# A change to a kernel

A Trainium2 kernel in raw Bass. Each change is traced through the code before it is run; then its result is given, and at the end why.

## The inputs

From the reference program:

~~~python
D_MODEL = 1024
BATCH = 1
SEQ = 256
DEPTH = 1
DEC_BATCH = 8
DEC_SEQ = 4
PAST_LEN = 1024
PAGE_SIZE = 128
MIX_W = D_MODEL
POOL_W = MIX_W // 2
POOL_WINDOWS = (2, 4, 8, 16)
N_POOL_GROUPS = 4
POOL_GW = POOL_W // N_POOL_GROUPS
POOL_STATE = 15
ATT_W = MIX_W - POOL_W
HEAD_DIM = 128
N_HEADS = ATT_W // HEAD_DIM
IDX_HEADS = 8
IDX_DIM = 64
TOPK_MAX = 256
ROPE_THETA = 10000.0
Q_BLOCK = 128
N_KEYS = 128
N_EXPERTS = N_KEYS * N_KEYS
PEER_HEADS = 8
PEER_TOPK = 16
PEER_QDIM = 256
PEER_HALF = PEER_QDIM // 2
PEER_BLOCK = 128
EPS = 1e-6
SPLIT_SIZES = (POOL_W, N_HEADS * HEAD_DIM, HEAD_DIM, HEAD_DIM, IDX_HEADS * IDX_DIM, IDX_DIM, IDX_HEADS)
IN_W = POOL_W + N_HEADS * HEAD_DIM + 2 * HEAD_DIM + IDX_HEADS * IDX_DIM + IDX_DIM + IDX_HEADS
kernel_name = "hybrid_pool_dsa_peer_step"
_drawn_inputs = setup_inputs
def setup_inputs(seed: int = 0) -> dict:
    key = jax.random.key(seed)
    ks = jax.random.split(key, 24)
    f32 = jnp.float32
    n_pages = PAST_LEN // PAGE_SIZE
    n_used = DEC_BATCH * n_pages
    n_pool = (n_used * 5 + 3) // 4
    nrm = lambda k, shape, s: jax.random.normal(k, shape, f32) * s
    perm = jax.random.permutation(ks[0], n_pool)[:n_used]
    return {
        "x_prompt": nrm(ks[1], (BATCH, SEQ, D_MODEL), 1.0),
        "x_sample": nrm(ks[2], (DEC_BATCH, DEC_SEQ, D_MODEL), 1.0),
        "cache_k": nrm(ks[3], (DEPTH, n_pool, PAGE_SIZE, HEAD_DIM), 1.0),
        "cache_v": nrm(ks[4], (DEPTH, n_pool, PAGE_SIZE, HEAD_DIM), 1.0),
        "cache_ik": nrm(ks[5], (DEPTH, n_pool, PAGE_SIZE, IDX_DIM), 1.0),
        "state_pool": nrm(ks[6], (DEPTH, DEC_BATCH, POOL_STATE, POOL_W), 1.0),
        "page_table": perm.reshape(DEC_BATCH, n_pages).astype(jnp.int32),
        "norm1_g": 1.0 + nrm(ks[7], (DEPTH, D_MODEL), 0.02),
        "w_in": nrm(ks[8], (DEPTH, D_MODEL, IN_W), D_MODEL ** -0.5),
        "q_norm_g": 1.0 + nrm(ks[9], (DEPTH, HEAD_DIM), 0.02),
        "k_norm_g": 1.0 + nrm(ks[10], (DEPTH, HEAD_DIM), 0.02),
        "w_pool": nrm(ks[11], (DEPTH, N_POOL_GROUPS, POOL_GW, POOL_GW), POOL_GW ** -0.5),
        "pool_scale": 1.0 + nrm(ks[12], (DEPTH, POOL_W), 0.1),
        "w_o": nrm(ks[13], (DEPTH, MIX_W, D_MODEL), MIX_W ** -0.5),
        "norm2_g": 1.0 + nrm(ks[14], (DEPTH, D_MODEL), 0.02),
        "w_pq": nrm(ks[15], (DEPTH, D_MODEL, PEER_HEADS * PEER_QDIM), D_MODEL ** -0.5),
        "sub_keys": nrm(ks[16], (DEPTH, PEER_HEADS, 2, N_KEYS, PEER_HALF), PEER_HALF ** -0.5),
        "expert_u": nrm(ks[17], (DEPTH, N_EXPERTS, D_MODEL), D_MODEL ** -0.5),
        "expert_v": nrm(ks[18], (DEPTH, N_EXPERTS, D_MODEL), 0.35),
    }
def setup_inputs(seed=0):
    import zlib
    import numpy as np
    out = dict(_drawn_inputs(seed))
    spreads = {}
    factors = {'q_norm_g': 5.968, 'norm2_g': 2.8}
    for name, (base, spread) in spreads.items():
        noise = np.random.default_rng([zlib.crc32(name.encode()), seed]).standard_normal(out[name].shape)
        drawn = base * np.exp(spread * noise) if base else spread * noise
        out[name] = __import__('jax').numpy.asarray(drawn.astype(out[name].dtype))
    for name, factor in factors.items():
        out[name] = (out[name] * factor).astype(out[name].dtype)
    return out
~~~

## The kernel

This version passes the check below. Parts that the changes do not touch are left out, as marked.

~~~python
from contextlib import ExitStack
import numpy as np
import concourse.bass as bass
from concourse import mybir
ALU = mybir.AluOpType
ACT = mybir.ActivationFunctionType
AX = mybir.AxisListType.X
F32 = mybir.dt.float32
F32R = mybir.dt.float32r
BF16 = mybir.dt.bfloat16
I32 = mybir.dt.int32
U32 = mybir.dt.uint32
P = 128
# ... lines 14 to 17 left out
TAKEN = -3e38
WINDOWS = (2, 4, 8, 16)
def shape_constants(SEQ, DB, DS, PAST, NH, HD, IH, ID, NST):
    NT = SEQ + DB * DS
    pos = np.concatenate([np.arange(SEQ), np.tile(PAST + np.arange(DS), DB)]).astype(np.float32)
# ... lines 23 to 68 left out
def hybrid_kernel(nc, x_t, cache_kt, cache_v, cache_ikt, state_pool, page_table, gain_cols, head_gains,
# ... lines 70 to 73 left out
    DB, NPG = page_table.shape
    SEQ = k_prompt.shape[2]
    DS = k_sample.shape[2]
    D = x_t.shape[0] * x_t.shape[1]
    HD, PAGE = cache_kt.shape[2:]
    ID = cache_ikt.shape[2]
    NPOOL = cache_kt.shape[1]
    PAST = NPG * PAGE
    NST, PW = state_pool.shape[2:]
    NG = w_pool.shape[1]
    NH = (D - PW) // HD
# ... lines 85 to 87 left out
    ZQ = IN_W // 4
    IH = (IN_W - PW - NH * HD - 2 * HD - ID) // (ID + 1)
    TK = 16
    KC = D // P
    NS = DB * DS
    NT = SEQ + NS
    TILES = ((0, P), (P, P), (SEQ, NS))
    KEYS = PAST + DS
    KSEL_P = min(256, SEQ // 4)
    KSEL_S = min(256, KEYS // 4)
# ... lines 98 to 105 left out
    assert SEQ == 2 * P and NS == 32 and D == 8 * P and PAGE == P and HD == P and NK == P and NG == 4
    assert DS == 4 and DB == 8 and IH == 8 and ID == 64 and NH == 4 and RH == 8 and NPG == 8
    ctx = ExitStack()
    psum = ctx.enter_context(nc.psum_tensor("psum", [P, 8, BANK], F32))
# ... lines 110 to 118 left out
    def take(name, shape, dt=F32):
        n = (int(np.prod(shape[1:])) * (2 if dt == BF16 else 4) + 31) // 32 * 8
        t = at(name, cur[0], shape, dt)
        cur[0] += n
        return t
# ... lines 124 to 138 left out
    kT = take("kT", [P, DB, PAST])
    ikT = at("ikT", F0, [ID, DB, PAST])
# ... lines 141 to 175 left out
    q_hi_c = at("q_hi_c", W0, [P, 3, KC, P], F32R)
    prob_p = take("prob_p", [P, NH, SEQ])
    sr_s = at("sr_s", cur[0], [P, 4, NK])
    h_rows = at("h_rows", cur[0], [NS, D])
# ... lines 180 to 196 left out
    cur[0] = F0 + NK * NT
    hT = at("hT", cur[0], [P, KC, NT])
    cat_lo = at("cat_lo", cur[0], [P, KC, SEQ], F32R)
    cat_p = at("cat_p", cur[0], [P, NG, SEQ])
    cur[0] += KC * NT
    sq = at("sq", cur[0], [P, KC, NT])
    log_s = at("log_s", cur[0], [P, 2, KEYS])
    QK = PAST // 4
    QW = QK + 1
    SEL = cur[0]
    score4 = at("score4", D0 + NG * NT, [P, QW])
    above4 = at("above4", D0, [P, QW])
    equal4 = at("equal4", D0 + 264, [P, QW])
    rank4 = at("rank4", D0 + 528, [P, QK])
    rel_s = take("rel_s", [P, 2, 4, QW])
    work4 = at("work4", SEL, [P, QW])
    sorted4 = at("sorted4", SEL + 264, [P, QK])
    other2 = at("other2", SEL + 520, [2 * NS, QK])
    pairs2 = [at(f"pairs2_{i}", SEL + 776 + 256 * i, [2 * NS, QK]) for i in range(2)]
    cur[0] += 8
    q_hi_ab = take("q_hi_ab", [P, 2, KC, P], F32R)
    qkT = take("qkT", [P, NH + 1, NT])
# ... lines 219 to 224 stand in the diff
    iq_s = take("iq_s", [64, DB, IH, DS])
    q_ring = at("q_ring", cur[0], [P, 2, SEQ])
    fold = take("fold", [P, 2, P])
    fold_iw = take("fold_iw", [NS, 2, P])
    pnewT = take("pnewT", [NS, 2, P])
    rstd_a = take("rstd_a", [P, NT])
    rstd_b = take("rstd_b", [P, NT])
    ik_new = take("ik_new", [64, NS])
    w_fold = take("w_fold", [P, 2, NS])
    pnew = take("pnew", [P, 2, NS])
    assert cur[0] <= F0 + NK * NT + 10 * D
    cur[0] = F0 + NK * NT + 10 * D
    rope_tmp = take("rope_tmp", [P, 4, (NH + 1) * HD // 2])
    head_sq = take("head_sq", [P, NH + 1, HD])
    idx_tmp = take("idx_tmp", [P, 4, (IH + 1) * ID // 2])
    gain5 = take("gain5", [P, NH + 1, HD])
    rope = take("rope", [P, 3, HD + ID])
    cat_s = at("cat_s", F0 + NK * NT + 10 * D + 4352, [P, KC, NS])
    iota = take("iota", [P, P])
    assert cur[0] <= F0 + NK * NT + 10 * D + 2 * KC * NT
    cur[0] = F0 + NK * NT + 10 * D + 2 * KC * NT
    pages = take("pages", [1, DB * NPG], I32)
# ... lines 247 to 249 left out
    ones = take("ones", [P, P])
# ... lines 251 to 272 left out
    raw_more = at("raw_more", cur[0] + 2 * D, [P, 2, KC, P])
    lo_more = at("lo_more", cur[0] + 2 * D, [P, 2, KC, P], F32R)
    i_pair = at("i_pair", cur[0], [P, 2, NB, 2, NU], F32R)
    rows_in = take("rows_in", [P, 2, D])
    w_high = at("w_high", cur[0] + D, [P, SEQ], F32R)
    w_ratio = at("w_ratio", cur[0] + D + SEQ, [P, SEQ])
    w_floor = at("w_floor", cur[0] + D + 2 * SEQ, [P, SEQ])
    cur[0] += 2 * D
# ... lines 281 to 288 left out
    H0 = cur[0]
    h_split = take("h_split", [P, KC, 2, SEQ], F32R)
    u_low = take("u_low", [P, 2, SEQ])
    cur[0] = H0
    x_res = take("x_res", [P, KC, NT])
    h_wide = take("h_wide", [P, D])
    y_acc = take("y_acc", [P, D])
    y_out = at("y_out", F0, [P, 2, D])
    assert cur[0] <= H0 + 2 * KC * SEQ + 2 * SEQ
    fab_ps = psum[:, 0, P:P + 2 * RH * TK].rearrange("p (c n) -> p c n", c=2)
    iota_ps = psum[:, 0, 0:P]
    top_ps = psum[:, 0, 3 * P:3 * P + 3 * RH].rearrange("p (t h) -> p t h", t=3)
    sum_ps = psum[:, 0, 3 * P + 3 * RH:3 * P + 6 * RH].rearrange("p (t h) -> p t h", t=3)
    sib_ps = psum[:, 1, 0:RSLOTS * TK].rearrange("p (r a) -> p r a", a=TK)
    fab_int = psum[:, 1, RSLOTS * TK:RSLOTS * TK + 2 * RH * TK].bitcast(U32).rearrange("p (c n) -> p c n", c=2)
    x1_save = nc.dram_tensor("x1_save", [P, KC, NT], F32, kind="Internal").ap()
    h_save = nc.dram_tensor("h_save", [NS, D], F32, kind="Internal").ap()
    S = Named(nc, ctx)
    w_slice_in = [ctx.enter_context(nc.semaphore(f"w_slice_in{i}")) for i in range(SLICES)]
    row_in = [ctx.enter_context(nc.semaphore(f"row_in{i}")) for i in range(2)]
    v_more_in = [ctx.enter_context(nc.semaphore(f"v_more_in{i}")) for i in range(2)]
# ... lines 310 to 317 stand in the diff
        return q_hi_ab[:, q] if q < 2 else q_hi_c[:, (q - 2) % 3]
    def q_low(r):
        return q_lo[:, (KC + r) % SLICES]
    def bc(ap, axis, n):
        a = ap.unsqueeze(axis)
        shape = list(a.shape)
        shape[axis] = n
        return a.to_broadcast(shape)
    FRONT = 16
    SPAN = (P, SEQ)
    W_IK = (28, 16, 20)
    K_SP = 44
    V_SP = 24
    V_OVER = 3 * NPG
    K_POOL = DB * NPG - K_SP
    UNITS = ((0, 2), (0, 3), (0, 1), (1, 2), (1, 3), (1, 1), (0, 0), (1, 0))
    CHUNKS = (0, 2, 4, 6, 1, 3, 5, 7)
    EXP_AT = 32
    SLOT_BANKS = (7, 6, 1)
    SLOTS_AT = 44
    G_AT = 48
# ... lines 339 to 390 left out
    def rs_copy(act, copy, q4):
        act.wait_ge(S["rs_psum"], 4 * q4 + 4)
        for t in range(2):
            a = copy(sr[:, t, 4 * q4:4 * q4 + 4, :].rearrange("p a b -> p (a b)"), psum[:, 4 + t, :])
        a.then_inc(S["rs_copied"], 1)
    with nc.Block() as block:
        @block.sync
        def _(sp):
# ... lines 399 to 409 left out
            def load_slice(q):
                old = q - SLICES
                if old >= Q_SAMPLE:
                    sp.wait_ge(S["rq_s_psum"], (old - Q_SAMPLE) // 4 + 1)
                elif old >= Q_PQ:
                    sp.wait_ge(S["rq_psum"], old - Q_PQ + 1)
                elif old >= 4:
                    sp.wait_ge(S["wo_psum"], 2 * (old - 4) + 2)
                elif old >= 0:
                    sp.wait_ge(S["wo_half"], old + 1)
                src = w_o_half[q] if q < Q_PQ else w_pq_cols[(q - Q_PQ) % RSLOTS]
                sp.dma_start(w_slice[:, q % SLICES], src).then_inc(w_slice_in[q % SLICES], 16)
# ... lines 422 to 428 left out
            for q in range(0, EARLY):
                load_slice(q)
# ... lines 431 to 433 left out
            for q in range(EARLY, 4):
                load_slice(q)
            def v_loads(i, n):
                page_loads(sp, DB * NPG - V_SP + i, cache_v, v_cache[:].rearrange("p b n d -> p (b n d)"), HD,
                           S["v_in_sp"], n)
            k_loads(24, K_SP - 24)
            load_slice(4)
            sp.wait_ge(S["log_p_psum"], 2)
            v_loads(0, 4)
            for i in range(1, 4):
                load_slice(4 + i)
                v_loads(4 * i, 4)
            for q in range(8, 12):
                load_slice(q)
            v_loads(16, V_SP - 16)
            sp.wait_ge(S["zp_copied"], 8)
            sp.wait_ge(S["rope_done"], 3)
            sp.wait_ge(S["idx_rope_done"], 3)
            for outs, col, w in ((( k_prompt, k_sample), O_K, HD), ((v_prompt, v_sample), O_V, HD),
                                 ((ik_prompt, ik_sample), O_IK, ID)):
                for t, (t0, n) in enumerate(TILES):
# ... lines 455 to 465 stand in the diff
                sp.dma_start(w_o_sb[:, i].rearrange("p a k j -> p (a k) j"), w_o_half[i]).then_inc(S["w_o_in"], 16)
            for q in range(22, Q_SAMPLE):
                load_slice(q)
            def load_u(row, slot):
                sp.dma_start(w_raw[:, slot], expert_ut[bass.ds(row, 1)].rearrange("a p c j -> p (a c) j")
                             ).then_inc(w_in_ring[slot], 16)
            def load_v(v):
                r = v % V_RING
                if v >= V_RING:
                    sp.wait_ge(S["prod_done"], NU + v - V_RING + 1)
                elif r < RING:
# ... lines 477 to 484 stand in the diff
            for n in range(FRONT):
                sp.wait_ge(S["prod_done"], n + 1)
                load_u(n + RING, n % RING)
                if n % 4 == 1 and n < 12:
                    q = Q_SAMPLE + SLICES * (n // 4 + 1)
                    for i in range(SLICES):
                        load_slice(q + i)
                if n == 8:
                    sp.wait_ge(S["rows_copied"], 2)
                    sp.dma_start(h_save, h_rows[:]).then_inc(S["h_saved"], 16)
                if n == 11:
                    sp.dma_start(x1_save, xT[:]).then_inc(S["x1_saved"], 16)
            with sp.Fori(FRONT // RING + 1, G_AT // RING) as m:
                for s in range(RING):
                    sp.wait_ge(S["prod_done"], RING * m + (s - RING + 1))
                    load_u(RING * m + s, s)
            for n in range(G_AT, NU):
                sp.wait_ge(S["prod_done"], n - RING + 1)
                load_u(n, n % RING)
            for v in range(NU):
                load_v(v)
# ... lines 506 to 523 left out
        def _(pe):
# ... lines 525 to 527 left out
            def token_ssq():
                pe.wait_ge(S["ones_set"], 1)
                pe.wait_ge(S["sq_summed"], 1)
                for t in range(2):
                    pe.matmul(psum[:, 4, 4 * t:4 * t + 4], sq[:, 0, t * P:(t + 1) * P], ones[:, 0:4], start=True,
                              stop=True, skip_group_check=True)
                for j in range(4):
                    mm = pe.matmul(psum[32 * j:32 * j + 32, 4, 8:12], sq[:, 0, SEQ:NT], ones[:, 0:4], start=True,
# ... lines 536 to 565 left out
            def scores_s(g, q, keys, new, banks):
                for lo, w, bank in ((0, BANK, banks[0]), (BANK, BANK, banks[1]), (PAST, DS, banks[2])):
                    for j in range(4):
                        k = new(4 * g + j) if lo == PAST else keys(4 * g + j)[:, lo:lo + w]
# ... lines 570 to 574 left out
            pe.wait_ge(S["rstd_half"], 1)
# ... lines 576 to 746 left out
            for i in (3, 5, 6, 7):
# ... lines 748 to 750 left out
                mm = pe.matmul(psum[:, 0, 0:SEQ], ones[:, :], sq2[:, CHUNKS[i], 0:SEQ], start=(i == 3),
                               stop=(i == KC - 1))
            mm.then_inc(S["ssq_done"], 1)
            def sample_logits(g):
                pe.wait_ge(S["k_in"], 16 * K_SP)
                pe.wait_ge(S["k_in_pool"], 16 * K_POOL)
                scores_s(g, q_s, lambda b: kT[:, b, :], lambda b: qkT[:, NH, SEQ + b * DS:SEQ + (b + 1) * DS],
                         ((2, 3, 4), (6, 7, 5))[g]).then_inc(S["log_g_done"], 1)
# ... lines 759 to 779 left out
            def rq(r, first=0, last=KC):
                if first == 0:
                    q_ready(r)
                    pe.wait_ge(S["rq_copied"], r - 1)
                out = psum[:, r % 2, 0:SEQ]
                for k in range(first, last):
                    for a in range(2):
                        pe.matmul(out, q_high(r)[:, k, :], h_split[:, k, a], start=(k == 0 and a == 0), stop=False)
                    mm = pe.matmul(out, q_low(r)[:, k, :], h_split[:, k, 0], start=False, stop=(k == KC - 1))
                if last == KC:
                    mm.then_inc(S["rq_psum"], 1)
            def rs(r):
                pe.wait_ge(S["rq_copied"], r + 1)
                if r == 0:
                    pe.wait_ge(S["keys_in"], 16)
                    pe.wait_ge(S["log_s_copied"], 2)
                q4 = r // 4
                if r % 4 == 0 and r >= 4:
                    pe.wait_ge(S["rs_copied"], q4)
                for t in range(2):
                    mm = pe.matmul(psum[:, 4 + t, (r % 4) * NK:(r % 4 + 1) * NK], q_ring[:, r % 2, t * P:(t + 1) * P],
                                   keysT[:, r, :], start=True, stop=True)
# ... lines 802 to 808 stand in the diff
                    for c in range(4):
                        rows = slice(32 * c, 32 * c + 32)
                        mm = pe.matmul(psum[:, (2, 3, 6, 7)[c], w0:w0 + w], fold16[rows, g, :], bias4[rows, w0:w0 + w],
                                       start=True, stop=True, skip_group_check=True, tile_position=(32 * c, 0))
                mm.then_inc(S["spread_psum"], 1)
            def sample_probs(g):
                pe.wait_ge(S["pnew_ready"], g + 1)
                if g:
                    pe.wait_ge(S["sT_copied"], 1)
                for n in range(NPG):
                    tr(psum[:, 2 + n // 4, (n % 4) * P:(n % 4 + 1) * P], log_s[:, g, n * P:(n + 1) * P])
                tr(psum[0:NS, 6 + g, P:2 * P], pnew[:, g, :]).then_inc(S["sT_psum"], 1)
            def sample_values(g):
                pe.wait_ge(S["v_in"], 16 * (DB * NPG - V_SP))
                pe.wait_ge(S["v_in_sp"], 16 * V_SP)
                pe.wait_ge(S["sT_copied"], g + 1)
                for n in range(-1, NPG):
                    for j in range(4):
                        rows = slice(32 * j, 32 * j + 32)
                        a, b = ((pnewT[:, g, rows], z[0:NS, 2, O_V:O_V + HD]) if n < 0 else
                                ((probT_s, probT)[g][:, n, rows], v_cache[:, 4 * g + j, n, :]))
                        mm = pe.matmul(psum[rows, 6 + g, 0:HD], a, b, start=(n < 0), stop=(n == NPG - 1),
                                       tile_position=(0, 32 * j), skip_group_check=True)
                mm.then_inc(S["ys_psum"], 1)
            def sample_heads():
                for g in range(2):
                    pe.wait_ge(S["ys_copied"], g + 1)
                    tr(psum[:, 2 + g, 0:P], ys_rows[:, g, :]).then_inc(S["ys_psum"], 1)
            def sample_wo():
                pe.wait_ge(S["w_o_in"], 16 * KC)
                pe.wait_ge(S["ys_copied"], 4)
                for k in range(KC):
                    for j in range(4):
                        mm = pe.matmul(psum[32 * j:32 * j + 32, 6, 0:2 * P], cat_s[:, k, :],
                                       w_o_sb[:, 4 * (k // 4) + j, :, k % 4, :], start=(k == 0), stop=(k == KC - 1),
                                       tile_position=(0, 32 * j), skip_group_check=True)
                mm.then_inc(S["wo_s_psum"], 1)
            def sample_wo_t():
                pe.wait_ge(S["wo_rows_copied"], 1)
                for a in range(2):
                    mm = tr(psum[:, 7, a * P:(a + 1) * P], wo_rows[:, a, :])
                mm.then_inc(S["wo_sT_psum"], 1)
            def sample_ssq():
                pe.wait_ge(S["sq_summed"], 2)
                pe.matmul(psum[:, 2, 0:NS], ones[:, :], rstd_b[:, SEQ:NT], start=True, stop=True
                          ).then_inc(S["ssq_done"], 1)
            sample_logits(0)
            sample_logits(1)
            rq_first()
# ... lines 858 to 897 stand in the diff
                    pe.wait_ge(S["h2_s_ready"], 1)
                for j in range(4):
                    slice_in(KC + RSLOTS + 4 * i + j)
                if i:
                    pe.wait_ge(S["rq_s_copied"], i)
                for k in range(KC):
                    for j in range(4):
                        mm = pe.matmul(psum[32 * j:32 * j + 32, 6, 0:P], h2[:, k, SEQ:NT], w_slice[:, j, k, :],
                                       start=(k == 0), stop=(k == KC - 1), tile_position=(0, 32 * j),
                                       skip_group_check=True)
                mm.then_inc(S["rq_s_psum"], 1)
            def rq_s_t(i):
                pe.wait_ge(S["rq_s_copied"], i + 1)
                if i:
                    pe.wait_ge(S["q_tr_copied"], i)
                tr(psum[:, 7, 0:P], q_rows[:, i % 2, :]).then_inc(S["q_tr_psum"], 1)
            def rs_s():
                pe.wait_ge(S["q_tr_copied"], 4)
                for j in range(4):
                    for i in range(4):
                        mm = pe.matmul(psum[32 * i:32 * i + 32, 0, j * NK:(j + 1) * NK],
# ... lines 919 to 1042 left out
        def _(act):
            def copy(out, in_):
                return act.activation(out, in_, ACT.Copy)
# ... lines 1046 to 1048 left out
            act.wait_ge(S["rstd_half"], 1)
            act.activation(rstd_a[:, 0:12], rstd_b[:, 0:12], ACT.Sqrt).then_inc(S["rstd_root"], 1)
# ... lines 1051 to 1137 left out
                     psum[:, 2 + lo:4, :].rearrange("p a b -> p (a b)")).then_inc(S["pT_copied"], 1)
            def copy_yb(t):
                act.wait_ge(S["yb_psum"], t + 1)
                copy(cat_hi_a[:, :, t * P:(t + 1) * P], psum[:, t, :].rearrange("p (h t) -> p h t", h=NH)
                     ).then_inc(S["yb_copied"], 1)
            for g in range(NG):
                act.wait_ge(S["pool_psum"], NG + g + 1)
                pooled, gain = psum[:, 4 + (g + 1) % 4, :], gains[:, 2 * KC + g:2 * KC + g + 1]
                act.activation(cat_hi_p[:, g, :], pooled[:, 0:SEQ], ACT.Copy, scale=gain)
                act.activation(cat_p[:, g, :], pooled[:, 0:SEQ], ACT.Copy, scale=gain)
                act.activation(cat_s[:, g, :], pooled[:, SEQ:NT], ACT.Copy, scale=gain).then_inc(S["pool_copied"], 1)
            high_o(2)
            prompt_exp(0)
            high_o(3)
            copy_pT(0)
            prompt_exp(1)
            high_o(4)
            copy_pT(1)
            copy_yb(0)
            high_o(5)
            copy_yb(1)
            high_o(6)
# ... lines 1160 to 1166 stand in the diff
                act.wait_ge(S["x1_prompt"], i + 1)
                act.activation(sq2[:, c, 0:SEQ], xT[:, c, 0:SEQ], ACT.Square).then_inc(S["sq2_ready"], 1)
                if i in (3, 5):
                    high_q(i // 2 - 1)
# ... lines 1171 to 1182 stand in the diff
                    act.wait_ge(S["prod_done"], n - 3)
                copy(w_hi[:, s], w_raw[:, s]).then_inc(S["w_hi_ready"], 1)
            def copy_q(r):
                act.wait_ge(S["rq_psum"], r + 1)
                if r >= 2:
                    act.wait_ge(S["rs_psum"], r - 1)
                copy(q_ring[:, r % 2, :], psum[:, r % 2, 0:SEQ]).then_inc(S["rq_copied"], 1)
            def sample_exp(g):
                act.wait_ge(S["s_max"], g + 1)
                act.activation(log_s[:, g, :], log_s[:, g, :], ACT.Exp, bias=small[:, 42 + g:43 + g], scale=SC,
                               accum_out=small[:, 44 + g:45 + g]).then_inc(S["s_exp"], 1)
            def copy_sT(g):
                act.wait_ge(S["sT_psum"], g + 1)
                copy((probT_s, probT)[g][:].rearrange("p a b -> p (a b)"),
                     psum[:, 2:4, :].rearrange("p a b -> p (a b)"))
                copy(pnewT[:, g, :], psum[0:NS, 6 + g, P:2 * P]).then_inc(S["sT_copied"], 1)
            for c in range(KC):
                act.wait_ge(S["h2_ready"], c + 1)
# ... lines 1201 to 1259 stand in the diff
                v_landed(act, v)
                act.wait_ge(S["prod_done"], NU + v - 3)
                copy(w_hi[:, v % RING], v_raw(v)).then_inc(S["w_hi_ready"], 1)
            def next_w(s, m, n, free=True):
                split_w((s + 3) % RING, m + (1 if s == 0 else 2), n + 3, free)
            def ahead(m, s, free=True):
                n = RING * m + s
                act.wait_ge(S["prod_done"], n + 1)
                act.activation(store[:, bass.ds(n, 1)].rearrange("p a t -> p (a t)"), psum[:, 2 + s, 0:SEQ], ACT.Gelu
                               ).then_inc(S["act_free"], 1)
                next_w(s, m, n, free)
            def hot_i(k):
                act.wait_ge(S["i_high_ready"], k + 1)
                for b in range(NB):
                    t = NB * k + b
                    a = act.activation(i_pair[:, k % 2, b, 1, :], i_pair[:, k % 2, b, 0, :].bitcast(F32), ACT.Copy,
                                       scale=w_ratio[:, t:t + 1])
                a.then_inc(S["i_low_ready"], 1)
            def weighing(k):
                n, s = G_AT + k, k % RING
                done = weighed(k)
                act.wait_ge(S["prod_done"], n + 1)
# ... lines 1282 to 1377 left out
        def _(pool):
            steps = [0]
            def settle(ins):
                steps[0] += 1
                ins.then_inc(S["pool_step"], 1)
                pool.wait_ge(S["pool_step"], steps[0])
            pool.memset(ones[:, :], 1.0).then_inc(S["ones_set"], 1)
# ... lines 1385 to 1448 left out
            def low_q(r):
                pool.wait_ge(S["q_hi_ready"], KC + r + 1)
                pool.tensor_tensor(q_low(r), w_slice[:, (KC + r) % SLICES], q_high(r).bitcast(F32), ALU.subtract
                                   ).then_inc(S["q_lo_pool"], 1)
# ... lines 1453 to 1461 left out
            for r in range(Q_FIRST):
                low_q(r)
# ... lines 1464 to 1500 left out
        def _(dve):
            steps = [0]
            def settle(ins):
                steps[0] += 1
                ins.then_inc(S["dve_step"], 1)
                dve.wait_ge(S["dve_step"], steps[0])
            def inverse_mean(out, in_, n, half):
                settle(dve.tensor_scalar(out, in_, 1.0 / n, EPS, ALU.mult, ALU.add))
                dve.reciprocal(out, out).then_inc(half, 1)
            dve.wait_ge(S["gains_in"], 16 * len(gain_loads))
            for c in range(KC):
# ... lines 1512 to 1514 left out
                if c % 2 == 1:
                    dve.wait_ge(S["sq_ready"], c + 1)
                    ins = dve.tensor_tensor(sq[:, c - 1, :], sq[:, c - 1, :], sq[:, c, :], ALU.add)
            settle(ins)
            for c in (0, 4):
                ins = dve.tensor_tensor(sq[:, c, :], sq[:, c, :], sq[:, c + 2, :], ALU.add)
            settle(ins)
            dve.tensor_tensor(sq[:, 0, :], sq[:, 0, :], sq[:, 4, :], ALU.add).then_inc(S["sq_summed"], 1)
            dve.wait_ge(S["ssq_done"], 1)
            inverse_mean(rstd_b[:, 0:12], psum[:, 4, 0:12], D, S["rstd_half"])
            def rope_qk(i):
# ... lines 1526 to 1534 left out
                inverse_mean(small[0:n, 8:8 + NH + 1], small[0:n, 0:NH + 1], HD, S["head_var"])
# ... lines 1536 to 1556 left out
            for j in range(4):
                rows = slice(32 * j, 32 * j + 32)
                ins = dve.tensor_scalar(z[0:NS, 2, ZQ * j:ZQ * (j + 1)], psum[rows, 0, 0:ZQ], rstd_a[rows, 8:9], None,
                                        ALU.mult)
            ins.then_inc(S["z_s_copied"], 1)
# ... lines 1562 to 1604 left out
            def norm2_p(_):
                dve.wait_ge(S["ssq_done"], 2)
                inverse_mean(rstd_b[:, 0:SEQ], psum[:, 0, 0:SEQ], D, S["rstd_half"])
# ... lines 1608 to 1620 left out
            every = ones[:, 0:1].to_broadcast([P, QK])
# ... lines 1622 to 1630 left out
            def join(_):
                dve.tensor_copy(other2[quads[0], :], sorted4[quads[1], :])
                settle(dve.tensor_copy(other2[quads[1], :], sorted4[quads[3], :]))
                settle(dve.tensor_copy(sorted4[quads[1], :], sorted4[quads[2], :]))
                settle(dve.tensor_tensor(pairs2[0][:, :], first2, other2[:, ::-1], ALU.max))
            def order(stage):
                a, b = (pairs2[(stage + i) % 2][:, :].rearrange("p (n h d) -> p n h d", h=2, d=QK >> (stage + 1))
                        for i in range(2))
                dve.tensor_tensor(b[:, :, 0], a[:, :, 0], a[:, :, 1], ALU.max)
                settle(dve.tensor_tensor(b[:, :, 1], a[:, :, 0], a[:, :, 1], ALU.min))
            def cut(_):
                ends = pairs2[STAGES % 2]
# ... lines 1643 to 1645 left out
                for q in quads:
                    ins = dve.tensor_copy(limit4[q, :], most)
                ins.then_inc(S["limit_ready"], 1)
                dve.wait_ge(S["limit_ready"], 1)
            def tally(_):
# ... lines 1651 to 1657 left out
                for c, q in enumerate(quads):
                    ins = dve.tensor_copy(tallies[:, :, c], counts4[q, :])
                settle(ins)
                dve.tensor_tensor_scan(rank4[:, :], equal4[:, 0:QK], equal4[:, 0:QK], 0.0, ALU.add, ALU.max)
                settle(dve.tensor_reduce(spare, tallies[:, 0, :], AX, ALU.add))
            def admit(_):
# ... lines 1664 to 1668 left out
                for c, q in enumerate(quads):
                    ins = dve.tensor_copy(room4[q, :], room[:, :, c])
                settle(ins)
# ... lines 1672 to 1676 left out
            STAGES = 8
            assert QK == 1 << STAGES and ROUNDS * 8 == KSEL_S == QK
            rounds(6)
            rope_qk(2)
            rounds(5)
            select_p(0)
            rounds(3)
            select_p(1)
            norm_p(0)
            rounds(2)
            max_p(1)
            rounds(2)
            norm_p(1)
            def low_yb(t):
                dve.wait_ge(S["yb_copied"], t + 1)
                cols = slice(t * P, (t + 1) * P)
                dve.tensor_tensor(cat_lo[:, NG:NG + NH, cols], psum[:, t, :].rearrange("p (h t) -> p h t", h=NH),
                                  cat_hi_a[:, :, cols].bitcast(F32), ALU.subtract).then_inc(S["cat_lo_a"], 1)
            rounds(4)
            low_yb(0)
            rounds(4)
            low_yb(1)
            rounds(2)
            add_wo(0)
            for i in range(1, KC):
                add_wo(i)
# ... lines 1703 to 1711 stand in the diff
                dve.wait_ge(S["h_hi_p"], c + 2)
                dve.tensor_tensor(h_split[:, c:c + 2, 1, :], h2[:, c:c + 2, 0:SEQ],
                                  h_split[:, c:c + 2, 0, :].bitcast(F32), ALU.subtract).then_inc(S["h_lo_p"], 1)
            def low_q(r):
# ... lines 1716 to 1736 stand in the diff
                settle(dve.tensor_reduce(small[:, 40 + g:41 + g], log_s[:, g, :], AX, ALU.max))
                dve.tensor_scalar(small[:, 42 + g:43 + g], small[:, 40 + g:41 + g], -SC, None, ALU.mult
                                  ).then_inc(S["s_max"], 1)
            def norm_s(g):
                dve.wait_ge(S["s_exp"], g + 1)
                settle(dve.reciprocal(small[:, 46 + g:47 + g], small[:, 44 + g:45 + g]))
# ... lines 1743 to 1757 stand in the diff
            dve.wait_ge(S["wo_sT_psum"], 1)
            x_s = xT[:, :, SEQ:NT].rearrange("p (b a g) t -> p a b g t", a=2, g=2)
            for a in range(2):
                ins = dve.tensor_tensor(x_s[:, a], x_s[:, a], psum[:, 7, a * P:(a + 1) * P].rearrange(
                    "p (g b t) -> p b g t", g=2, b=2), ALU.add)
            ins.then_inc(S["x1_ready"], 1)
            dve.wait_ge(S["sq2_ready"], KC + 1)
            dve.tensor_reduce(rstd_b[:, SEQ:NT], sq2[:, :, SEQ:NT].rearrange("p c t -> p t c"), AX, ALU.add
                              ).then_inc(S["sq_summed"], 1)
            dve.wait_ge(S["ssq_done"], 3)
            inverse_mean(rstd_b[:, SEQ:NT], psum[:, 2, 0:NS], D, S["rstd_half"])
            dve.wait_ge(S["rstd_root"], 3)
            settle(dve.tensor_tensor(h2[:, :, SEQ:NT], xT[:, :, SEQ:NT], bc(rstd_a[:, SEQ:NT], 1, KC), ALU.mult))
            dve.tensor_tensor(h2[:, :, SEQ:NT], h2[:, :, SEQ:NT], bc(gains[:, KC:2 * KC], 2, NS), ALU.mult
                              ).then_inc(S["h2_s_ready"], 1)
            def best16(tiles, values, places, left, sources):
                items = [(t, i) for t in tiles for i in range(len(sources[t]))]
                for t, i in items:
                    ins = dve.max(values[t][i][:, 0:8], sources[t][i])
                settle(ins)
                for t, i in items:
                    dve.max_index(places[t][i][:, 0:8], values[t][i][:, 0:8], sources[t][i])
                    ins = dve.match_replace(left[t][i], values[t][i][:, 0:8], sources[t][i], TAKEN)
                settle(ins)
                for t, i in items:
                    ins = dve.max(values[t][i][:, 8:16], left[t][i])
                settle(ins)
                for t, i in items:
                    ins = dve.max_index(places[t][i][:, 8:16], values[t][i][:, 8:16], left[t][i])
                settle(ins)
            def route(tiles, h0, blocks):
                four, two = range(2 * h0, 2 * h0 + 4), (h0, h0 + 1)
                slot = {t: i for i, t in enumerate(tiles)}
                best16(tiles, {t: [sv[:, t, r] for r in four] for t in tiles},
                       {t: [si[:, t, r] for r in four] for t in tiles},
                       {t: [rwork[:, slot[t], i] for i in range(4)] for t in tiles}, blocks)
                for t in tiles:
                    for i, h in enumerate(two):
                        ins = dve.tensor_tensor(cand[:, slot[t], i], bc(sv[:, t, 2 * h], 2, TK),
                                                bc(sv[:, t, 2 * h + 1], 1, TK), ALU.add)
                settle(ins)
# ... lines 1799 to 1856 left out
            def hots(k):
                if k >= 2:
                    dve.wait_ge(S["g_psum"], k - 1)
                for b in range(NB):
                    t = NB * k + b
                    ins = dve.tensor_scalar(i_pair[:, k % 2, b, 0, :], iota_ps, iT[:, t:t + 1], wT[:, t:t + 1],
                                            ALU.is_equal, ALU.mult)
                ins.then_inc(S["i_high_ready"], 1)
# ... lines 1865 to 1886 left out
                dve.tensor_tensor(g[:, 0:n], g[:, 0:n], low[:, 0:n], ALU.add).then_inc(S["dve_step"], 1)
# ... lines 1888 to 1896 left out
            def sum_row(u):
                dve.wait_ge(row_in[u % 2], 16 * (NS // 2 + u // 2 + 1))
                if u == 0:
                    dve.wait_ge(S["a_s_ready"], 1)
                    settle(dve.tensor_tensor(a_s[:, :], a_s[:, :], g_s[:, :], ALU.mult))
                    ins = dve.tensor_scalar(y_acc[:, :], rows_in[:, 0, :], a_s[:, 0:1], None, ALU.mult)
                else:
                    dve.wait_ge(S["rows_summed"], u)
                    ins = dve.scalar_tensor_tensor(y_acc[:, :], rows_in[:, u % 2, :], a_s[:, u:u + 1], y_acc[:, :],
                                                   ALU.mult, ALU.add)
                ins.then_inc(S["rows_summed"], 1)
# ... lines 1908 to 1960 left out
def kernel(**inputs):
# ... lines 1962 to 1965 left out
    SEQ, D = inputs["x_prompt"].shape[1:]
    DB, DS, _ = inputs["x_sample"].shape
    _, _, PAGE, HD = inputs["cache_k"].shape
    ID = inputs["cache_ik"].shape[3]
    NST, PW = a["state_pool"].shape[2:]
    NH = (D - PW) // HD
    IH = (inputs["w_in"].shape[2] - PW - NH * HD - 2 * HD - ID) // (ID + 1)
    PAST = a["page_table"].shape[1] * PAGE
    KC = D // P
# ... lines 1975 to 1978 left out
    x = np.concatenate([inputs["x_prompt"].reshape(SEQ, D), inputs["x_sample"].reshape(DB * DS, D)])
# ... lines 1980 to 1995 left out
    a.update(shape_constants(SEQ, DB, DS, PAST, (D - PW) // HD, HD, IH, ID, NST))
    outs = [("y_p", (2, P, D)), ("y_s", (P, D // P, DB * DS)),
# ... lines 1998 to 2005 left out
    y = np.ascontiguousarray(r.results[0]["y_p"]).reshape(1, SEQ, D)
    y_s = np.ascontiguousarray(r.results[0]["y_s"].transpose(2, 1, 0)).reshape(DB, DS, D)
    return (y, y_s) + tuple(r.results[0][n] for n, _ in outs[2:])
~~~

## The check

Each version is built for the chip and then run in the instruction-level simulator with its race detector on. The run must end, and the outputs must be finite and agree with the reference within bounds. A version can fail by a data race, a semaphore race, a deadlock, NaN or inf, wrong values, a read of memory that it has not written, or a refusal by the build. The simulator fills memory that was never written with NaN and refuses most reads of bytes that still belong to an earlier tile.

## Change 1, to the kernel above

~~~diff
--- before.py
+++ after.py
@@ -219,6 +219,7 @@
     fold16 = take("fold16", [P, 2, P], BF16)
     bias4 = take("bias4", [P, QW], BF16)
     mark4 = take("mark4", [P, 16])
+    few_s = take("few_s", [P, 2, DS])
     assert cur[0] <= F0 + NK * NT + 8 * D
     cur[0] = F0 + NK * NT + 8 * D
     q_s = take("q_s", [P, DB, 8, DS])
@@ -310,8 +311,8 @@
     w_in_ring = [ctx.enter_context(nc.semaphore(f"w_in_ring{i}")) for i in range(RING)]
     Q_FIRST = 3
     def q_high(r):
-        if r >= 13:
-            return q_hi_c[:, r - 13]
+        if r >= 14:
+            return q_hi_c[:, r - 14]
         i = r % 3 if r < 9 else (r - 9) % 2
         return q_hi_x[:] if i == 2 else q_hi_ab[:, i]
     def o_high(q):
@@ -455,11 +456,11 @@
                     dst = outs[0][0, 0, t0:t0 + n, :] if t < 2 else outs[1][0].rearrange("b s d -> (b s) d")
                     sp.dma_start(dst, z[0:n, t, col:col + w]).then_inc(S["rows_out"], 16)
             sp.dma_start(pool_prompt[0, 0], z[P - NST:P, 1, 0:PW]).then_inc(S["rows_out"], 16)
+            for q in range(12, 14):
+                load_slice(q)
             for b in range(DB):
                 sp.dma_start(pool_sample[0, b, NST - DS:NST, :], z[b * DS:(b + 1) * DS, 2, 0:PW]
                              ).then_inc(S["rows_out"], 16)
-            for q in range(12, 14):
-                load_slice(q)
             sp.wait_ge(S["log_g_done"], 2)
             for i in range(8):
                 load_slice(14 + i)
@@ -477,8 +478,9 @@
                     sp.wait_ge(S["prod_done"], NU - RING + v + 1)
                 sp.dma_start(v_raw(v).rearrange("p c j -> p (c j)"), v_rows[v]
                              ).then_inc(w_in_ring[r] if r < RING else v_more_in[r - RING], 16)
-            sp.wait_ge(S["wo_s_psum"], 1)
             for s in range(RING):
+                if s == 2:
+                    sp.wait_ge(S["sT_psum"], 2)
                 load_u(s, s)
             for q in range(Q_SAMPLE, Q_SAMPLE + SLICES):
                 load_slice(q)
@@ -802,7 +804,7 @@
                 mm.then_inc(S["rs_psum"], 1)
             def sample_spread(g):
                 pe.wait_ge(S["bias_s_ready"], 1)
-                pe.wait_ge(S["log_s_copied"], 2)
+                pe.wait_ge(S["log_s_copied"], 4)
                 if g:
                     pe.wait_ge(S["s_max"], 1)
                 for w0, w in ((0, QK), (QK, 1)):
@@ -858,40 +860,38 @@
             rq(2)
             rs(0)
             rs(1)
-            for r in range(3, 5):
+            for r in range(3, 7):
                 rq(r)
                 rs(r - 1)
             sample_spread(0)
-            for r in range(5, 7):
+            for r in range(7, 9):
                 rq(r)
                 rs(r - 1)
             sample_spread(1)
-            for r in range(7, 10):
+            for r in range(9, 11):
                 rq(r)
                 rs(r - 1)
             sample_probs(0)
-            rq(10, 0, 4)
+            rq(11, 0, 4)
             sample_probs(1)
-            rq(10, 4)
-            rs(9)
-            rq(11)
+            rq(11, 4)
             rs(10)
+            rq(12)
+            rs(11)
             sample_values(0)
             sample_values(1)
-            rq(12)
-            rs(11)
+            rq(13)
+            rs(12)
             sample_heads()
-            rq(13, 0, 2)
+            rq(14, 0, 2)
             sample_wo()
-            rq(13, 2, 4)
+            rq(14, 2, 4)
             sample_wo_t()
-            rq(13, 4)
-            rs(12)
-            rq(14)
+            rq(14, 4)
             rs(13)
-            sample_ssq()
             rq(15)
             rs(14)
+            sample_ssq()
             rs(15)
             def rq_s(i):
                 if i == 0:
@@ -1160,7 +1160,7 @@
             high_o(7)
             def high_q(r):
                 act.wait_ge(w_slice_in[(KC + r) % SLICES], 16 * ((KC + r) // SLICES + 1))
-                if 3 <= r < 13:
+                if 3 <= r < 14:
                     act.wait_ge(S["rq_psum"], r - 1 if r >= 11 else r - 2)
                 copy(q_high(r), w_slice[:, (KC + r) % SLICES]).then_inc(S["q_hi_ready"], 1)
             for i, c in enumerate(CHUNKS):
@@ -1171,12 +1171,14 @@
             high_q(2)
             act.wait_ge(S["rstd_half"], 2)
             act.activation(rstd_a[:, 0:SEQ], rstd_b[:, 0:SEQ], ACT.Sqrt).then_inc(S["rstd_root"], 1)
+            def copy_few(g):
+                act.wait_ge(S["log_g_done"], g + 1)
+                copy(few_s[:, g, :], psum[:, (4, 5)[g], 0:DS]).then_inc(S["log_s_copied"], 1)
             def copy_log(g):
-                act.wait_ge(S["log_g_done"], g + 1)
                 act.wait_ge(S["limit_ready"], 1)
-                big, few = ((2, 4), (6, 5))[g]
-                copy(log_s[:, g, 0:PAST], psum[:, big:big + 2, :].rearrange("p a b -> p (a b)"))
-                copy(log_s[:, g, PAST:KEYS], psum[:, few, 0:DS]).then_inc(S["log_s_copied"], 1)
+                big = (2, 6)[g]
+                copy(log_s[:, g, 0:PAST], psum[:, big:big + 2, :].rearrange("p a b -> p (a b)")
+                     ).then_inc(S["log_s_copied"], 1)
             def split_w(s, q, n, free=True):
                 act.wait_ge(w_in_ring[s], 16 * q)
                 if free:
@@ -1201,59 +1203,62 @@
                 copy(h_split[:, c, 0, :], h2[:, c, 0:SEQ]).then_inc(S["h_hi_p"], 1)
             copy_q(0)
             high_q(3)
+            copy_few(0)
+            copy_few(1)
             copy_q(1)
+            high_q(4)
+            copy_q(2)
             copy_log(0)
-            high_q(4)
+            high_q(5)
+            copy_q(3)
             copy_log(1)
-            for r in range(5, 7):
-                copy_q(r - 3)
-                high_q(r)
+            high_q(6)
+            copy_q(4)
             high_q(7)
-            copy_q(4)
             act.wait_ge(S["rows_out"], 16 * (9 + 1 + DB))
             rs_copy(act, copy, 0)
+            copy_q(5)
             high_q(8)
-            copy_q(5)
+            copy_q(6)
+            high_q(9)
             sample_exp(0)
-            high_q(9)
-            copy_q(6)
+            copy_q(7)
             high_q(10)
-            copy_q(7)
+            copy_q(8)
             sample_exp(1)
-            copy_q(8)
             rs_copy(act, copy, 1)
+            copy_q(9)
             high_q(11)
-            copy_q(9)
+            copy_q(10)
+            high_q(12)
             copy_sT(0)
             copy_sT(1)
-            high_q(12)
-            copy_q(10)
             copy_q(11)
+            high_q(13)
+            copy_q(12)
             for g in range(2):
                 act.wait_ge(S["ys_psum"], g + 1)
                 copy(ys_rows[:, g, :], psum[:, 6 + g, 0:HD]).then_inc(S["ys_copied"], 1)
-            high_q(13)
-            copy_q(12)
+            high_q(14)
+            rs_copy(act, copy, 2)
+            copy_q(13)
             for g in range(2):
                 act.wait_ge(S["ys_psum"], g + 3)
                 c0 = g * 4 * DS
                 copy(cat_s[:, NG:NG + NH, c0:c0 + 4 * DS].rearrange("p h (j s) -> p h j s", j=4),
                      psum[:, 2 + g, 0:P].rearrange("p (j h s) -> p h j s", j=4, s=DS)[:, 0:NH]
                      ).then_inc(S["ys_copied"], 1)
-            rs_copy(act, copy, 2)
-            high_q(14)
+            high_q(15)
             act.wait_ge(S["wo_s_psum"], 1)
             copy(wo_rows[:].rearrange("p a b -> p (a b)"), psum[:, 6, 0:2 * P]).then_inc(S["wo_rows_copied"], 1)
-            high_q(15)
+            copy_q(14)
+            split_w(0, 1, 0, False)
             act.wait_ge(S["x1_ready"], 1)
             act.activation(sq2[:, :, SEQ:NT], xT[:, :, SEQ:NT], ACT.Square).then_inc(S["sq2_ready"], 1)
-            copy_q(13)
-            copy_q(14)
-            split_w(0, 1, 0, False)
+            copy_q(15)
+            split_w(1, 1, 1, False)
             act.wait_ge(S["rstd_half"], 3)
             act.activation(rstd_a[:, SEQ:NT], rstd_b[:, SEQ:NT], ACT.Sqrt).then_inc(S["rstd_root"], 1)
-            copy_q(15)
-            split_w(1, 1, 1, False)
             rs_copy(act, copy, 3)
             split_w(2, 1, 2, False)
             def split_v(v):
@@ -1703,9 +1708,6 @@
                 if done[0] < ROUNDS and i < KC - 1:
                     rounds(1)
             assert done[0] == ROUNDS
-            join(0)
-            for stage in range(STAGES):
-                order(stage)
             norm2_p(0)
             h2_p(0)
             for c in range(0, KC, 2):
@@ -1716,21 +1718,29 @@
                 dve.wait_ge(S["q_hi_ready"], KC + r + 1)
                 dve.tensor_tensor(q_low(r), w_slice[:, (KC + r) % SLICES], q_high(r).bitcast(F32), ALU.subtract
                                   ).then_inc(S["q_lo_dve"], 1)
+            join(0)
+            order(0)
+            order(1)
+            low_q(3)
+            for stage in range(2, 5):
+                order(stage)
+            low_q(4)
+            for stage in range(5, STAGES):
+                order(stage)
             cut(0)
-            low_q(3)
+            low_q(5)
             tally(0)
-            low_q(4)
+            low_q(6)
             admit(0)
-            low_q(5)
-            low_q(6)
             def bar(g):
                 dve.wait_ge(S["spread_psum"], g + 1)
                 past = log_s[:, g, 0:PAST].rearrange("p (a k) -> p a k", k=QK)
                 new = log_s[:, g, PAST:KEYS].rearrange("p (a k) -> p a k", k=1)
+                few = few_s[:, g, :].rearrange("p (a k) -> p a k", k=1)
                 for i, bank in enumerate((2, 6)):
                     dve.tensor_tensor(past[:, 2 * i:2 * i + 2], past[:, 2 * i:2 * i + 2],
                                       psum[:, bank:bank + 2, 0:QK], ALU.add)
-                    ins = dve.tensor_tensor(new[:, 2 * i:2 * i + 2], new[:, 2 * i:2 * i + 2],
+                    ins = dve.tensor_tensor(new[:, 2 * i:2 * i + 2], few[:, 2 * i:2 * i + 2],
                                             psum[:, bank:bank + 2, QK:QW], ALU.add)
                 settle(ins)
             def max_s(g):
@@ -1743,15 +1753,15 @@
                 settle(dve.tensor_scalar(log_s[:, g, :], log_s[:, g, :], small[:, 46 + g:47 + g], None, ALU.mult))
                 dve.tensor_tensor(pnew[:, g, :].rearrange("p (b s) -> p b s", b=DB), bc(own[:, g, :], 2, DS),
                                   bc(log_s[:, g, PAST:KEYS], 1, DB), ALU.mult).then_inc(S["pnew_ready"], 1)
+            low_q(7)
             bar(0)
-            low_q(7)
             max_s(0)
             low_q(8)
             bar(1)
             low_q(9)
             max_s(1)
+            norm_s(0)
             low_q(10)
-            norm_s(0)
             norm_s(1)
             for r in range(11, RSLOTS):
                 low_q(r)
~~~

### Trace

1. The diff, in order.
 - `few_s` is added, [P,2,4] F32, before an assert.
 - `q_high`: r = 13 moves to `q_hi_ab[:,0]`; 14 and 15 use `q_hi_c` 0 and 1.
 - SP: slices 12 and 13 load before the `pool_sample` DMAs.
 - SP: `load_u` drops the `wo_s_psum` wait; s = 2 waits `sT_psum` 2.
 - PE: `sample_spread` waits `log_s_copied` 4; the rq/rs/sample order shifts; `sample_ssq` moves down.
 - ACT: the `high_q` wait now includes r = 13; `copy_few` is split from `copy_log`; the main sequence is reordered.
 - DVE: join/order/cut move behind `h2_p`, among `low_q`; `bar` reads `few_s`; `norm_s(0)` comes before `low_q(10)`.

2. Space, in words from F0+NK*NT. KC*NT = 2304. `rel_s` is 2056, reaching 4360; the +8 gives 4368. `q_hi_ab` 2048 gives 6416, `qkT` 1440 gives 7856, `fold16` 128 gives 7984. `bias4` is 514 bytes, padded to 136 words: 8120. `mark4` gives 8136 and `few_s` 8 gives 8144. The limit 8*D is 8192, so 192 bytes remain. `hT`, `sq` and `log_s` all end at or below 4608.

3. Does r = 13 overwrite a live `q_hi_ab[:,0]`? Users of slot 0 from r = 9 on are r = 9, 11, 13. `if 3 <= r < 14` with `r - 1 if r >= 11` makes high_q(13) wait `rq_psum` 12, so rq(11) has completed. r = 12 waits 11, covering rq(10) in slot 1. r = 9 waits 7, covering rq(6), also slot 0. DVE's low_q(11) precedes rq(11) through `q_ready`.

4. high_q(14) and high_q(15) have no `rq_psum` wait. Their slots 0 and 1 of `q_hi_c` have no other rq user. Slice indices mod `SLICES` = 4 (rq_s uses j 0..3): slice 22 is loaded only after `rq_psum` 22-4-8+1 = 11, so `q_lo` slot 2 of r = 10 is free for low_q(14). high_q(14) still follows `ys_psum` 2, as the first `q_hi_c` write of this phase did before.

5. The split copy. The logits of g = 0 use banks 2, 3, 4; g = 1 uses 6, 7, 5. `copy_few` reads `(4, 5)[g]` after `log_g_done` g+1, bringing `log_s_copied` to 1, 2; `copy_log` then brings 3, 4. rs(0) writes banks 4 and 5 after `log_s_copied` 2, exactly when both small reads have ended. `sample_spread` writes 2, 3, 6, 7 after 4. All increments come from ACT in its FIFO order, so neither wait can be met by a different pair.

6. Who writes `log_s[:, g, PAST:KEYS]` now? `bar` does: out `new`, in `few[:, 2*i:2*i+2]` and PSUM. Shapes are [P,2,1] on each side, with one PSUM input, which the Trainium skill allows VectorE. i = 0 and 1 write all four columns before `settle`, and `max_s` reads them after it. `few_s` is ordered through `log_s_copied` 4, then `spread_psum`.

7. Does moving join/order later expose the SEL scratch? `pairs2`, `sorted4` and `other2` lie in SEL..SEL+1288, under `log_s`. ACT's `copy_log` still waits `limit_ready`, incremented in `cut` after every order stage. Prompt h2, written by `h2_p`, likely does not sit on this scratch.

8. First trips for deadlock. ACT: copy_q(0), high_q(3), copy_few 0 and 1, copy_q(1), high_q(4), copy_q(2), then copy_log(0), which needs `cut`. DVE before `cut` needs low_q(3) and low_q(4), thus high_q(4), already issued. PE: rs(0) needs `log_s_copied` 2, satisfied. rq(3) needs low_q(3); rs(2) needs `rq_copied` 3, from copy_q(2). Slice 12 for high_q(4) waits only `rq_psum` 1. The delayed `pool_sample` DMAs follow slice 13, `rq_psum` 2, so ACT's `rows_out` wait of 288 is reachable.

9. Middle trips. rs_copy(0) needs rs(3), which follows rq(4); copy_q(3) supplies its `rq_copied` 4. rs(4) then needs `rs_copied` 1. copy_q(6) needs rq(6), which follows rs(4): satisfied. sample_exp(0) needs bar(0), which needs sample_spread(0) after rs(5), `rq_copied` 6 from copy_q(5). copy_q(8) needs rq(8) with low_q(8) after max_s(0): no cycle. sample_exp(1) needs spread(1) after rs(7), `rq_copied` 8 from copy_q(7). rs_copy(1) needs rs(7), before rs(8)'s wait on `rs_copied` 2. copy_q(10) needs low_q(10), behind norm_s(0), with `s_exp` 1 long met.

10. Late trips. copy_sT(0) needs sample_probs(0) after rs(9), `rq_copied` 10. rq(11,0,4) needs low_q(11) after norm_s(1), `s_exp` 2; copy_sT(1) frees the values. copy_q(11) needs the rest of rq(11). copy_q(12) comes before the ys copies, and rq(12) precedes sample_values on PE. copy_q(13) follows rs_copy(2), needing rs(11), before values on PE in effect through rs order (rs(11) precedes sample_values). rs(12) needs `rs_copied` 3 and `rq_copied` 13. copy_q(14) needs rq(14,4) behind sample_wo_t, whose `wo_rows_copied` comes earlier on ACT. rs(14) needs 15. sample_ssq needs `sq_summed` 2, fed by the ACT square after split_w(0). copy_q(15) needs only rq(15), ahead of sample_ssq. rs(15) closes with `rq_copied` 16.

11. PSUM reuse. norm_s(0) stands after bar(1) on DVE, so `pnew_ready` 1 implies banks 2, 3, 6, 7 are read before sample_probs(0) writes 2, 3 and 6. sample_probs(1) waits `sT_copied` 1. sample_heads writes 2 and 3 after both sT copies. sample_ssq writes bank 2 after sample_wo waited `ys_copied` 4. sample_wo writes bank 6 after the same wait. No two engines meet on a bank.

12. The early `load_u`. The position of `w_raw` is left out. SP has passed load_slice(23), so `rq_psum` is 12: rq(11,4), after both sample_probs on PE, whose MATMULs the Trainium skill says complete in program order. `log_s` is then dead, which suits the wait at s = 2; the prompt's `cat_lo` was read by earlier w_o matmuls. Nothing printed places `probT` or `w_o_sb` under the ring.

13. The early split_w(0) and split_w(1). If `w_hi` lies under `q_hi_ab`, r = 12 and 13 must be finished: copy_q(14) waited `rq_psum` 15, copy_q(15) waited 16. split_w(0) follows the first and split_w(1) follows both, so the writes land on finished slots.

14. No ordering gap was met. The riskiest access is `load_u` into slots 0 and 1 without the old `wo_s_psum` wait; load_slice(23)'s `rq_psum` 12 covers its visible overlaps. What remains is unseen placement. The forecast is that the version passes.

Verdict before the run: it passes the check (chance of passing: 82 in 100).

### Result

The version failed with a data race.

~~~text
PsumBankConflict: PSUM bank conflict (core 0): PE WRITE(psum) and the earlier DVE READ(psum) both use PSUM bank 2, partitions 0-31, and nothing orders them: the earlier instruction is DVE instruction #277 and engine PE is only synchronized with DVE instructions through #276.
Prior Instruction I-10293 : DVE TensorScalarPtr wait:S[ssq_done]>=3 out=[dt.float32@rstd_b_133_set+256:[[288, 128], [1, 32]]] in=[dt.float32@psum_set+1024:[[4096, 128], [1, 32]], 0.0009765625, 0.000001] op0=AluOpType.mult reverse0=False op1=AluOpType.add reverse1=False apply_transpose=False is_tensor_scalar_addr=False is_scalar_tensor_tensor=False is_tensor_tensor_scan=False negate_second_output=False  update:S[dve_step]++1
Current Instruction I-2927 :  PE Matmult wait:S[w_lo_ready]>=1 out=[dt.float32@psum_set+1024:[[4096, 128], [1, 256]]] in=[dt.float32r@h_split_175_set:[[4096, 128], [1, 256]], dt.float32r@w_hi_170_set:[[4096, 128], [1, 128]]] start_tensor_calc=True stop_tensor_calc=False tile_size=(128, 128) tile_position=(0, 0) 
~~~

## Trying a fix

DVE #277 is the first half of `inverse_mean(rstd_b[:, SEQ:NT], psum[:, 2, 0:NS], ...)`, waiting on `ssq_done` 3; it reads bank 2. I-2927 is a PE matmul into bank 2 that waits only for `w_lo_ready` 1, likely expert unit 0. PE knows DVE only through #276, likely the `sq_summed` reduction before `sample_ssq`. Previously `copy_q(15)` stood behind ACT's `rstd_half` 3 wait, so `rs(15)`, waiting for `rq_copied` 16, ordered PE after the read. The change moved `copy_q(15)` ahead of that wait, and `split_w(0)` is also ahead, so neither orders it. PE must wait for the read itself. `rstd_half` 3 follows its `settle`; waiting after `rs(15)` keeps the new ACT order. Banks 3, 4 and 5 show no same slip: `split_w(1)` and `split_w(2)` follow their reading copies.

~~~diff
--- before.py
+++ after.py
@@ -894,4 +894,5 @@
             sample_ssq()
             rs(15)
+            pe.wait_ge(S["rstd_half"], 3)
             def rq_s(i):
                 if i == 0:
~~~

The third `rstd_half` increment comes from the reciprocal, after the bank 2 read has settled, so later PE writes are ordered. No cycle appears: `sample_ssq` and `rs(15)` are already issued, and DVE needs only `ssq_done` 3 from PE. The count is the one ACT already uses. The remaining risk is a second fault in left-out placement, such as `w_hi` or `w_lo` slots filled earlier than before, hidden behind this one. Chance of passing: 86 in 100.

The patched version passed the check.

The run confirms that the added `rstd_half` 3 wait closes the gap and builds no deadlock; the patched version was not run on a chip. The patch cures the fault. "PE must wait for the read itself" is too strong: `copy_q(15)` back behind ACT's wait would also order it. The PE lines that write the expert rows are left out, so the try's remark on banks 3, 4 and 5 is inferred from the printed ACT order; the passing run reported no fault there.

## Why change 1 failed

The Trainium skill's PSUM page gives the rule: TensorE writing while VectorE reads one bank and quadrant raises `PSUM_COLLISION` and can spoil the read. Before the change no printed line on PE from `sample_ssq` to `rs(15)` named that read; `rs(15)` inherited its end through ACT's program order. Moving `copy_q(15)` left its count intact but not what the count implied. A chip is exposed; the timing is not run.

The trace in hindsight. Step 11 went wrong with "No two engines meet on a bank". It ordered `sample_ssq`'s write to bank 2 against earlier users and did not ask who writes bank 2 after DVE's read. Step 10 held the clue, "copy_q(15) needs only rq(15), ahead of sample_ssq", but used it only against deadlock.

The printed `ahead` reads `psum[:, 2 + s, 0:SEQ]`, so row 0 lands in bank 2, and the ACT hunk shows the wait moving behind `copy_q(15)`. Step 13 checked the early splits only for `w_hi` lying over `q_hi_ab`.

Step 14's "No ordering gap was met" is false, and its choice of `load_u` as the riskiest access falls with it. The `take` totals in step 2 and the slice counts in steps 4 and 12 recount correctly. Step 7's remark on where prompt h2 lies is inference. Two slips did not decide the result: step 1 has `cut` moving behind `h2_p`, where it already stood, and step 10's "needs only rq(15)" leaves out `rs_psum` 14, which `rs(13)` gives earlier on PE.

To carry over. When an instruction that increments a semaphore is moved ahead of another wait on its engine, list what its count used to imply through that wait, then check every later access, in PSUM or SBUF, that was ordered only that way.
